# A change to a kernel

A Trainium2 kernel in raw Bass. Each change is traced through the code before it is run; then its result is given, and at the end why.

## The inputs

From the reference program:

~~~python
D_MODEL = 1024
BATCH = 1
SEQ = 256
DEPTH = 1
N_META = 16
CHUNK = 128
PAD_FRONT = CHUNK - N_META
D_MIX = D_MODEL
RET_HEADS = 4
RET_DK = D_MIX // 2 // RET_HEADS
RET_DV = D_MIX // 2 // RET_HEADS
MLSTM_HEADS = 4
MLSTM_DH = D_MIX // 2 // MLSTM_HEADS
CONV_K = 5
N_EXPERTS = 16
EC_CAPACITY = 2
D_FF = 128 * ((8 * D_MODEL // 3 + 127) // 128)
ROPE_BASE = 10000.0
EPS = 1e-6
NEG = -1e30
RET_QK = RET_HEADS * RET_DK
RET_V = RET_HEADS * RET_DV
ML_W = MLSTM_HEADS * MLSTM_DH
N_GATES = 4 * MLSTM_HEADS
PROJ_SIZES = (RET_QK, RET_QK, RET_V, RET_V, ML_W, ML_W, ML_W, ML_W, N_GATES)
PROJ_COLS = sum(PROJ_SIZES)
SPLIT_AT = tuple(int(s) for s in np.cumsum(PROJ_SIZES)[:-1])
CTX_LEN = 256
GRID_W = 64
H_A = 4
DK_A = 128
DV_A = 128
C_A = H_A * DV_A
SHORT_CONV = 5
CHUNK_2 = 64
H_B = 8
N_B = 64
C_B = H_B * N_B
LORA_W = 64
LORA_A = 64
LORA_G = 128
A_COLS = 4 * C_A + 4 * H_A
B_COLS = 3 * C_B + 2 * LORA_W + 2 * LORA_A + LORA_G
IN_COLS = A_COLS + B_COLS + 2 * D_MODEL
def setup_inputs(seed=0):
    out = dict(first_inputs(seed))
    for name, value in second_inputs(seed + 1).items():
        if name != "x":
            out[name + "_2"] = value
    return out
def setup_inputs(seed=0):
    import zlib
    import numpy as np
    out = dict(_drawn_inputs(seed))
    spreads = {}
    factors = {'conv_b': 4.911,
     'ada_b_2': 4.355,
     'norm_mix_g_2': 3.356,
     'norm_ffn_g_2': 2.678,
     'gdn_a_log_2': 3.359,
     'gdn_onorm_g_2': 6.382,
     'rwkv_w2_2': 5.988,
     'rwkv_a0_2': 5.411,
     'rwkv_k_k_2': 16.72,
     'rwkv_k_a_2': 3.621,
     'rwkv_lnx_g_2': 27.5,
     'rwkv_lnx_b_2': 180.083,
     'router_grp_b_2': 196.084,
     'router_exp_b_2': 22.429,
     'c_ctx_2': 2.819}
    for name, (base, spread) in spreads.items():
        noise = np.random.default_rng([zlib.crc32(name.encode()), seed]).standard_normal(out[name].shape)
        drawn = base * np.exp(spread * noise) if base else spread * noise
        out[name] = jnp.asarray(drawn.astype(out[name].dtype))
    for name, factor in factors.items():
        out[name] = (out[name] * factor).astype(out[name].dtype)
    return out
~~~

## The kernel

This version passes the check below. Parts that the changes do not touch are left out, as marked.

~~~python
from contextlib import ExitStack, contextmanager
import concourse.bass as bass
from concourse import mybir
import numpy as np
F32 = mybir.dt.float32
ALU = mybir.AluOpType
ACT = mybir.ActivationFunctionType
AX_X = mybir.AxisListType.X
P = 128
BANK = 512
D = 1024
KT = D // P
SEQ, N_META = 256, 16
TOKS = N_META + SEQ
# ... lines 15 to 18 left out
N_EXP, CAP = 16, 2 * TOKS // 16
SLOT = 64
PAIRS = N_EXP // 2
FF = 2816
FT = FF // P
RING, PIECE = 6, FF
# ... lines 25 to 31 left out
def param_columns():
    at, col = {}, 0
    for batch in PARAMS:
        for name, rows in batch:
            at[name] = col
            col += rows
    return at, col
CONSTS = [("ident", P), ("ones", P), ("half_ones", P), ("tri_le", P), ("tri_ge", P), ("tri_lt", P), ("tri_gt", P),
          ("iota", SLOT)]
CONSTS_A = [("rot", P), ("cos", TOKS), ("sin", TOKS), ("cosq", TOKS), ("sinq", TOKS), ("pos", TOKS), ("posj", 3)]
# ... lines 42 to 48 stand in the diff
    c = {
        "ident": np.eye(P), "ones": np.ones((P, P)), "half_ones": (row // 64 == colm // 64) * 1.0,
        "tri_le": (row <= colm) * 1.0, "tri_ge": (row >= colm) * 1.0,
# ... lines 52 to 54 left out
    half = P // 2
# ... lines 56 to 63 left out
    c["join"] = np.concatenate([*lower, *(m.T for m in lower)], 1) * 1.0
    twice = lambda m: np.concatenate([m[0:C7, 0:C7]] * 2, 0) * 1.0
    c["join7"] = np.concatenate([*(twice(m) for m in lower[:6]), *(twice(m.T) for m in lower[:6])], 1)
# ... lines 67 to 73 stand in the diff
    given, taken = {}, {}
    DBG = debug
    with ExitStack() as ctx:
        def sem(name):
            s = ctx.enter_context(nc.semaphore(name))
            given[name] = 0
            return s
# ... lines 81 to 86 left out
        def up(s, n=1):
            given[s.name] += n
            return n
        def due(eng, s, n=1):
            key = (str(eng.engine), s.name)
            taken[key] = taken.get(key, 0) + n
            return passed(eng, s) + taken[key]
        def own(eng, s):
            return passed(eng, s) + given[s.name]
# ... lines 96 to 110 left out
        def sb(name, cols):
            return ctx.enter_context(nc.sbuf_tensor(name, [P, cols], F32))
        ps = [ctx.enter_context(nc.psum_tensor(f"bank{i}", [P, BANK], F32)) for i in range(8)]
        ring = sb("ring", RING * PIECE)
        landed = [sem(f"slot{i}_landed") for i in range(RING)]
# ... lines 116 to 118 left out
        dve_order, act_order, pool_order = sem("dve_order"), sem("act_order"), sem("pool_order")
# ... lines 120 to 135 left out
        def column_pieces(w, c0, cols, halves=2):
            kts = KT // halves
            return [piece(w[h * kts * P:(h + 1) * kts * P, c0:c0 + cols].rearrange("(k p) c -> p k c", p=P),
                          kts * cols, "p (k c) -> p k c", {"k": kts}) for h in range(halves)]
        def rows_pieces(w, rows_at_once=2):
            n = w.shape[0] // P
            return [piece(w[i * P:min(i + rows_at_once, n) * P, :].rearrange("(k p) c -> p k c", p=P),
                          min(rows_at_once, n - i) * D, "p (k c) -> p k c", {"k": min(rows_at_once, n - i)})
                    for i in range(0, n, rows_at_once)]
        GC = sum(n for _, n in CONSTS)
        cst_all = sb("consts", GC)
        C = {}
        at = 0
        for name, n in CONSTS:
            C[name] = cst_all[:, at:at + n]
# ... lines 151 to 159 stand in the diff
            v = arena[:, top[0]:top[0] + cols]
            top[0] += cols
            assert top[0] <= arena.shape[1], top[0]
            return v.rearrange(shape, **names) if shape else v
        def pc(name, i):
            return prm[:, PCOL[name] + i:PCOL[name] + i + 1]
        mm = nc.tensor.matmul
        ACTV = nc.scalar.activation
        TT, TS, STT = nc.vector.tensor_tensor, nc.vector.tensor_scalar, nc.vector.scalar_tensor_tensor
        ident = C["ident"]
        h1 = ar(3 * D, "p (t d) -> p t d", t=3)
        mixer_floor = top[0]
        cst_a = ar(sum(n for _, n in CONSTS_A))
        at = 0
        for name, n in CONSTS_A:
            C[name] = cst_a[:, at:at + n]
# ... lines 176 to 221 left out
        def norm_act(act, src, tiles, buf=xn):
# ... lines 223 to 225 left out
            for t, (r, _) in enumerate(tiles):
                ACTV(ss[:r, t:t + 1], ss[:r, t:t + 1], ACT.Sqrt, scale=1.0 / D, bias=eps_col[:r, :]).then_inc(norm_std_ready, up(norm_std_ready))
                act.wait_ge(norm_std_ready, own(act, norm_std_ready))
        def norm_dve(dve, src, tiles, dst=xn):
            for t, (r, _) in enumerate(tiles):
# ... lines 231 to 234 left out
                signal = xn_ready if t == len(tiles) - 1 else dve_order
                ins.then_inc(signal, up(signal))
                dve.wait_ge(signal, own(dve, signal))
# ... lines 238 to 272 left out
        JOBS = [("mlstm", h) for h in range(H1)] + [("ret", h) for h in range(H1)]
# ... lines 274 to 278 left out
        def rows_product(pe, views, xT, tiles, base=0):
            n = sum(w.shape[1] for w, _, _, _ in views)
            at = 0
# ... lines 282 to 317 left out
        x_cur_ready, gate_done, hid_done, hid_turned, hidT_ready, y_read = (
# ... lines 319 to 343 left out
        def final_norm_dve(dve, src, dst):
            norm_dve(dve, src, TILES2, u2)
            for t in range(2):
                signal = final_ready if t else dve_order
# ... lines 348 to 351 left out
        x1 = h1[:, 1:3, :]
# ... lines 353 to 511 left out
        sgate_ready, merge_read, m_row_filled, m_row_read = (
            sem(n) for n in ("sgate_ready", "merge_read", "m_row_filled", "m_row_read"))
        top[0] = rwkv_floor
        N_GRP, PER_GRP = 4, 8
        N_EXP2, DE = N_GRP * PER_GRP, 256
        xn2 = ar(2 * D, "p (t d) -> p t d", t=2)
        m5_row = ar(D)
        g_out = ar(D)
        CAP2 = 64
        N_MORE = (2 * SEQ - N_EXP2) // CAP2
        N_TILES = N_EXP2 + N_MORE
        N_PAIRS2 = (N_TILES + 1) // 2
        GROUP = BANK // CAP2
# ... lines 525 to 534 stand in the diff
            C[name] = cst_d[:, at:at + n]
            at += n
        LG = N_GRP + N_EXP2
# ... lines 538 to 545 left out
        quad = ar(4 * 2, "p (n t) -> p n t", n=4)
        wt1, wt2 = quad[:, 2, :], quad[:, 3, :]
        mk1, mk2, mask, place, over = (ar(2 * N_EXP2, "p (t e) -> p t e", t=2) for _ in range(5))
        more, before, upto, delta = (ar(N_EXP2) for _ in range(4))
        owner, owner2 = (ar(N_MORE * N_EXP2, "p (j e) -> p j e", j=N_MORE) for _ in range(2))
        owner_f = ar(N_MORE)
        gsh = ar(2 * 2 * N_GROUPS2, "p (n t g) -> p n t g", n=2, t=2)
# ... lines 553 to 561 stand in the diff
        def moe_piece(e, which):
            w = (A["moe_w_gate_2"], A["moe_w_up_2"], A["moe_w_down_2"])[which].rearrange("g e k f -> (g e) k f")
            return w[bass.ds(e, 1), :, :].rearrange("o (k p) c -> p (o k) c", p=P)
        moe_order = []
        for i in range(N_PAIRS2):
# ... lines 567 to 572 stand in the diff
            n = moe_at[tau, which]
            k = n % len(moe_slots)
            pe.wait_ge(tile_landed[k], tile_count0[k] + 16 * (n // len(moe_slots) + 1))
# ... lines 576 to 580 left out
        summed_ready, out_ready = sem("summed_ready"), sem("out_ready")
        block = ctx.enter_context(nc.Block())
        @block.sync
        def _(sp):
# ... lines 585 to 602 left out
            def issue(lo, hi):
                for n in range(lo, hi):
                    src, view, k, _ = pieces[n]
                    if n >= RING:
                        sp.wait_ge(piece_used, n - RING + 1)
# ... lines 608 to 617 left out
            with looped(sp, LOOPS, PER) as i:
                for b in range(2):
                    for j in range(EXPERT_PIECES):
# ... lines 621 to 625 left out
                        sp.wait_ge(piece_used, i * PER["piece_used"] + n - RING + 1)
# ... lines 627 to 648 left out
            for dst, src in ((router_w[:, :, 0:N_GRP], A["router_grp_2"].rearrange("(k p) e -> p k e", p=P)),
# ... lines 650 to 654 left out
                sp.dma_start(dst, src).then_inc(moe_landed, up(moe_landed, 16))
            owner_of = {}
            for n, (tau, which) in enumerate(moe_order):
# ... lines 658 to 660 left out
                elif which == 0:
                    if tau == N_EXP2:
                        sp.wait_ge(owners_ready, due(sp, owners_ready))
# ... lines 664 to 676 left out
        def _(pool):
# ... lines 678 to 681 left out
            for i in range(8):
                kind = "q" if i < 4 else ""
                dst = (rqT if i < 4 else rkT)[:, i % 4, :]
                nc.gpsimd.tensor_tensor(dst, rot_in[:, i, :], C["cos" + kind], ALU.mult).then_inc(cos_done, up(cos_done))
# ... lines 686 to 688 left out
            for n, (kind, h) in enumerate(JOBS):
                for d in range(2 if kind == "mlstm" else 0):
                    for j, (r, off) in enumerate(TILES):
                        w = weights2[2 * (n % 2) + d][:r, j, off:off + r]
                        pool.wait_ge(masks_asked, due(pool, masks_asked))
                        nc.gpsimd.tensor_tensor(w, w, C["tri_le" if d == 0 else "tri_ge"][:r, :r], ALU.mult).then_inc(masks_done, up(masks_done))
# ... lines 695 to 703 left out
            nc.gpsimd.memset(xsT[:, N_EXP:N_EXP + 2], 0.0).then_inc(pool_order, up(pool_order))
# ... lines 705 to 710 left out
            with looped(pool, LOOPS, PER) as i:
                for b in range(2):
                    pool.wait_ge(piece_used, after_piece(i, b, 2 * KT - 1))
                    nc.gpsimd.tensor_copy(x_cur[b].unsqueeze(1), xsT[:, bass.ds(2 * i + b + 2, 1)]).then_inc(x_cur_ready, up(x_cur_ready))
# ... lines 715 to 728 left out
            for n in range(NC7):
                for d in range(2):
                    pool.wait_ge(ll_copied, due(pool, ll_copied))
                    for s0, s1 in ((0, 1), (1, 5)):
                        full = [P, s1 - s0, 4, C7]
                        nc.gpsimd.tensor_tensor(steps7[d][:, s0:s1], ll[d][:, 1].unsqueeze(1).to_broadcast(full),
                                                join7[:, 1 - d, s0 + 1:s1 + 1].unsqueeze(2).to_broadcast(full), ALU.mult).then_inc(steps7_ready, up(steps7_ready))
                        pool.wait_ge(steps7_ready, own(pool, steps7_ready))
            pool.drain().then_inc(phase_ended, 1)
            pool.wait_ge(phase_ended, phase_end(pool))
            pool.drain().then_inc(phase_ended, 1)
# ... lines 740 to 745 stand in the diff
            act.wait_ge(pad_ready, due(act, pad_ready))
            norm_act(act, h1, TILES)
            ACTV(tmp8, lgam, ACT.Abs).then_inc(act_order, up(act_order))
# ... lines 749 to 796 left out
            for n, (kind, h) in enumerate(JOBS):
                for d in range(2 if kind == "mlstm" else 1):
                    for j, (r, off) in enumerate(TILES):
# ... lines 800 to 802 left out
                        ACTV(w, w, ACT.Exp, scale=-1.0 if kind == "mlstm" else 1.0).then_inc(exps_ready, up(exps_ready))
# ... lines 804 to 829 left out
            act.drain().then_inc(y_read, up(y_read))
            with looped(act, LOOPS, PER) as i:
                for b in range(2):
                    for c, at, n in HID_BANKS:
# ... lines 834 to 837 left out
                        ACTV(hid[0:CAP, at:at + n], ps[c][0:CAP, 0:n], ACT.Silu).then_inc(silu_done, up(silu_done))
# ... lines 839 to 842 left out
                    last.then_inc(y_read, up(y_read))
# ... lines 844 to 959 left out
            def products7_act(n):
                for d in range(2):
                    act.wait_ge(prod7, due(act, prod7))
                    ACTV(ll[d].rearrange("p m q c -> p (m q c)"), ps[4 * d][:, :], ACT.Copy).then_inc(ll_copied, up(ll_copied))
# ... lines 964 to 972 left out
            for n in range(NC7):
                level7_act(0)
                for d in range(2):
                    act.wait_ge(turned7, due(act, turned7))
                    ACTV(bkT[d].rearrange("p m q c -> p (m q c)"), ps[4 * d + 3][:, :], ACT.Copy).then_inc(bkT_copied, up(bkT_copied))
                level7_act(1)
                for d in range(2):
                    act.wait_ge(u0_filled, due(act, u0_filled))
                    ACTV(u0[d], first7(4 * d + 2), ACT.Copy).then_inc(u0_copied, up(u0_copied))
                for i in (2, 3, 4):
                    level7_act(i)
                for d in range(2):
                    act.wait_ge(u7_filled, due(act, u7_filled))
                    ACTV(u7[d], first7(4 * d + 2), ACT.Copy, scale=-1.0).then_inc(u7_copied, up(u7_copied))
# ... lines 987 to 1005 left out
            act.wait_ge(m_row_filled, due(act, m_row_filled))
            for b in range(2):
                last = ACTV(mod_row[:, b * BANK:(b + 1) * BANK], ps[4 + b][:, :], ACT.Copy)
# ... lines 1009 to 1012 left out
            norm_act(act, x1, TILES2, xn2)
            act.wait_ge(m_row_filled, due(act, m_row_filled))
            for b in range(2):
                last = ACTV(m5_row[:, b * BANK:(b + 1) * BANK], ps[2 + b][:, :], ACT.Copy)
# ... lines 1017 to 1019 left out
            ACTV(gp, gp, ACT.Exp).then_inc(exp_ready, up(exp_ready))
            act.wait_ge(exp_ready, own(act, exp_ready))
# ... lines 1022 to 1038 stand in the diff
            nc.vector.memset(eps_col, EPS).then_inc(dve_order, up(dve_order))
            dve.wait_ge(dve_order, own(dve, dve_order))
            nc.vector.memset(small[:, 47:48], 1e-5 * 64).then_inc(dve_order, up(dve_order))
# ... lines 1042 to 1051 left out
            nc.vector.tensor_copy(prm[:, :], ps[7][:, 0:n_params]).then_inc(products_read, up(products_read))
            dve.wait_ge(products_read, own(dve, products_read))
            dve.wait_ge(softplus_out, due(dve, softplus_out))
            STT(lgam, lgam, 0.0, tmp8, ALU.min, ALU.subtract).then_inc(dve_order, up(dve_order))
            dve.wait_ge(dve_order, own(dve, dve_order))
            for k in range(KT):
                dve.wait_ge(xnT_ready, due(dve, xnT_ready))
                TS(uT[:, k, :], ps[k][:, 0:TOKS], pc("mix_norm_g", k), None, ALU.mult).then_inc(dve_order, up(dve_order))
# ... lines 1060 to 1062 left out
            for c in range(8):
                if c % 4 == 0:
                    dve.wait_ge(proj_read, due(dve, proj_read, 5 if c == 0 else 1))
                TS(qkm[:, c, :], conv_in[:, c, 0:TOKS], pc("conv_w", c), pc("conv_b", c), ALU.mult, ALU.add).then_inc(dve_order, up(dve_order))
                dve.wait_ge(dve_order, own(dve, dve_order))
                for j in range(1, 5):
                    signal = conv_in_ready if j == 4 else dve_order
                    STT(qkm[:, c, :], conv_in[:, c, j:j + TOKS], pc("conv_w", 8 * j + c), qkm[:, c, :], ALU.mult, ALU.add).then_inc(signal, up(signal))
                    dve.wait_ge(signal, own(dve, signal))
            dve.wait_ge(proj_ready, due(dve, proj_ready))
            for d in range(2):
                TS(lf_row, ps[2 + d][0:4, 0:TOKS], bias4[:, 2 + d:3 + d], None, ALU.add).then_inc(softplus_in, up(softplus_in))
                dve.wait_ge(softplus_in, own(dve, softplus_in))
                dve.wait_ge(softplus_out, due(dve, softplus_out))
                STT(lf_row, lf_row, 0.0, em_row(d), ALU.min, ALU.subtract).then_inc(dve_order, up(dve_order))
# ... lines 1078 to 1080 left out
                STT(g_row(d), ps[d][0:4, 0:TOKS], bias4[:, d:d + 1], b_row, ALU.add, ALU.subtract).then_inc(dve_order, up(dve_order))
# ... lines 1082 to 1088 left out
            for i in range(8):
                kind = "q" if i < 4 else ""
# ... lines 1091 to 1093 left out
                TT(part, ps[i][:, 0:TOKS], C["sin" + kind], ALU.mult).then_inc(dve_order, up(dve_order))
# ... lines 1095 to 1104 left out
            TS(tmp8, lgam, -1.0, None, ALU.mult).then_inc(dve_order, up(dve_order))
            dve.wait_ge(dve_order, own(dve, dve_order))
            def weigh(n):
                kind, h = JOBS[n]
# ... lines 1109 to 1111 left out
                for d in ways:
                    for j, (r, off) in enumerate(TILES):
                        c0, c1 = reach(j, d) if kind == "mlstm" else (0, TOKS)
                        w = weights2[2 * (n % 2) + d][:r, j, c0:c1]
                        if kind == "mlstm":
                            TS(w, ps[3 + d][:r, c0:c1], gate_cols[:r, j, 4 * d + h:4 * d + h + 1], 0.0, ALU.subtract, ALU.max).then_inc(exps_asked, up(exps_asked))
                            dve.wait_ge(exps_asked, own(dve, exps_asked))
                        else:
                            back = weights2[2 * (n % 2) + 1][:r, j, :]
                            TS(w, C["pos"][:r, :], C["posj"][:r, j:j + 1], 0.0, ALU.subtract, ALU.max).then_inc(dve_order, up(dve_order))
                            dve.wait_ge(dve_order, own(dve, dve_order))
                            TS(back, C["pos"][:r, :], C["posj"][:r, j:j + 1], 0.0, ALU.subtract, ALU.min).then_inc(dve_order, up(dve_order))
                            dve.wait_ge(dve_order, own(dve, dve_order))
                            TS(w, w, lgam[:r, h:h + 1], None, ALU.mult).then_inc(dve_order, up(dve_order))
                            dve.wait_ge(dve_order, own(dve, dve_order))
                            STT(w, back, tmp8[:r, 4 + h:5 + h], w, ALU.mult, ALU.add).then_inc(exps_asked, up(exps_asked))
# ... lines 1128 to 1130 left out
                for d in ways:
                    for j, (r, off) in enumerate(TILES):
# ... lines 1133 to 1135 left out
                        if kind == "mlstm":
                            STT(w[:, c0:c1], ps[j][:r, c0:c1], float(P) ** -0.5, w[:, c0:c1], ALU.mult, ALU.mult).then_inc(masks_asked, up(masks_asked))
# ... lines 1138 to 1144 left out
            def gather_heads(n):
                kind, h = JOBS[n]
# ... lines 1147 to 1209 left out
            for t, (r, _) in enumerate(TILES):
                for half in range(2):
                    cols = slice(half * BANK, (half + 1) * BANK)
                    signal = x_ready if (t, half) == (2, 1) else dve_order
# ... lines 1214 to 1306 left out
            for t, (r, _) in enumerate(TILES):
                for half in range(2):
                    cols = slice(half * BANK, (half + 1) * BANK)
                    signal = x_ready if (t, half) == (2, 1) else dve_order
# ... lines 1311 to 1338 left out
            for b in gdn_in:
# ... lines 1340 to 1342 left out
                signal = pad_ready2 if b is gdn_in[1] else dve_order
# ... lines 1344 to 1490 left out
            for b in shift_in:
                nc.vector.memset(b[:, :, :, 0:1], 0.0).then_inc(dve_order, up(dve_order))
                dve.wait_ge(dve_order, own(dve, dve_order))
                signal = pads7 if b is shift_in[1] else dve_order
# ... lines 1495 to 1645 left out
            for c in range(NCL):
# ... lines 1647 to 1661 left out
                for h in range(2):
                    rows = slice(C7 * h, C7 * (h + 1))
                    ins = TT(blocks(yx7, h), y[rows], var7[rows].unsqueeze(2).to_broadcast([C7, 4, C7]), ALU.mult)
                    signal = y7_ready if h else dve_order
# ... lines 1666 to 1700 left out
            for t in range(2):
                for half in range(2):
                    cols = slice(half * BANK, (half + 1) * BANK)
# ... lines 1704 to 1706 left out
                    TT(x1[:, t, cols], x1[:, t, cols], v, ALU.add).then_inc(dve_order, up(dve_order))
# ... lines 1708 to 1710 left out
            STT(gains2, mods[:, 4 * KT:5 * KT, 0], 1.0, prm[:, PCOL["norm_ffn_g_2"]:PCOL["norm_ffn_g_2"] + KT], ALU.add, ALU.mult).then_inc(dve_order, up(dve_order))
            dve.wait_ge(dve_order, own(dve, dve_order))
            norm_dve(dve, x1, TILES2, xn2)
            for k in range(KT):
                dve.wait_ge(xnT_ready, due(dve, xnT_ready))
                TS(tT[:, k, :], ps[k][:, 0:SEQ], gains2[:, k:k + 1], mods[:, 3 * KT + k, 0:1], ALU.mult, ALU.add).then_inc(tT_ready, up(tT_ready))
                dve.wait_ge(tT_ready, own(dve, tT_ready))
            dve.wait_ge(moe_landed, due(dve, moe_landed, 96))
            dve.wait_ge(logits_ready, due(dve, logits_ready))
            wide_t = lambda v, n: v.unsqueeze(2).to_broadcast([P, 2, n])
            def first_of(dst, cnt, v, best, n):
                TT(dst, v, wide_t(best, n), ALU.is_equal).then_inc(dve_order, up(dve_order))
# ... lines 1723 to 1727 left out
                TS(cnt, cnt, 1.0, None, ALU.is_equal).then_inc(dve_order, up(dve_order))
# ... lines 1729 to 1731 left out
            TT(logits, ps[0][:, 0:2 * LG].rearrange("p (t e) -> p t e", t=2), router_b.unsqueeze(1).to_broadcast([P, 2, LG]), ALU.add).then_inc(dve_order, up(dve_order))
            dve.wait_ge(dve_order, own(dve, dve_order))
            lgrp = logits[:, :, 0:N_GRP]
            nc.vector.tensor_reduce(gmax, lgrp, AX_X, ALU.max).then_inc(dve_order, up(dve_order))
# ... lines 1736 to 1739 left out
            nc.vector.tensor_reduce(psel, gp, AX_X, ALU.add).then_inc(dve_order, up(dve_order))
# ... lines 1741 to 1745 left out
            nc.vector.tensor_reduce(psel, gp, AX_X, ALU.max).then_inc(dve_order, up(dve_order))
            dve.wait_ge(dve_order, own(dve, dve_order))
            first_of(gsel, gcnt, gp, psel, N_GRP)
            TT(comb, logits[:, :, N_GRP:LG].rearrange("p t (g e) -> p t g e", g=N_GRP),
                 gsel.unsqueeze(3).to_broadcast([P, 2, N_GRP, PER_GRP]), ALU.mult).then_inc(dve_order, up(dve_order))
# ... lines 1751 to 1755 left out
            nc.vector.tensor_reduce(max1, ing, AX_X, ALU.max).then_inc(dve_order, up(dve_order))
            dve.wait_ge(dve_order, own(dve, dve_order))
            first_of(sel1, ecnt, ing, max1, PER_GRP)
            STT(rest, sel1, -3.0e38, ing, ALU.mult, ALU.add).then_inc(dve_order, up(dve_order))
            dve.wait_ge(dve_order, own(dve, dve_order))
            nc.vector.tensor_reduce(max2, rest, AX_X, ALU.max).then_inc(dve_order, up(dve_order))
            dve.wait_ge(dve_order, own(dve, dve_order))
            first_of(sel2, ecnt, rest, max2, PER_GRP)
            TT(wt2, max2, max1, ALU.subtract).then_inc(exp_asked, up(exp_asked))
# ... lines 1765 to 1771 left out
            TT(mask, mk1, mk2, ALU.add).then_inc(mask_ready, up(mask_ready))
            dve.wait_ge(mask_ready, own(dve, mask_ready))
            dve.wait_ge(exp_ready, due(dve, exp_ready))
            TS(wt1, wt2, 1.0, None, ALU.add).then_inc(dve_order, up(dve_order))
            dve.wait_ge(dve_order, own(dve, dve_order))
            nc.vector.reciprocal(wt1, wt1).then_inc(dve_order, up(dve_order))
            dve.wait_ge(dve_order, own(dve, dve_order))
            TT(wt1, wt1, psel, ALU.mult).then_inc(dve_order, up(dve_order))
            dve.wait_ge(dve_order, own(dve, dve_order))
            TT(wt2, wt2, wt1, ALU.mult).then_inc(dve_order, up(dve_order))
            dve.wait_ge(dve_order, own(dve, dve_order))
            over_t = lambda v: v.unsqueeze(1).to_broadcast([P, 2, N_EXP2])
            dve.wait_ge(place_filled, due(dve, place_filled))
            counts = ps[1][:, 2 * N_EXP2:3 * N_EXP2]
            nc.vector.tensor_copy(place, ps[1][:, 0:2 * N_EXP2].rearrange("p (t e) -> p t e", t=2))
            TS(more, counts, float(CAP2), None, ALU.is_gt).then_inc(dve_order, up(dve_order))
            dve.wait_ge(dve_order, own(dve, dve_order))
            for j in (2, 3):
                STT(more, counts, float(j * CAP2), more, ALU.is_gt, ALU.add).then_inc(dve_order, up(dve_order))
                dve.wait_ge(dve_order, own(dve, dve_order))
            nc.vector.tensor_tensor_scan(upto, C["ones"][:, 0:N_EXP2], more, 0.0, ALU.mult, ALU.add).then_inc(dve_order, up(dve_order))
            TS(over, place, float(CAP2), None, ALU.is_ge)
# ... lines 1794 to 1796 left out
            TS(delta, before, float(CAP2), float((N_EXP2 - 1) * CAP2), ALU.mult, ALU.add).then_inc(dve_order, up(dve_order))
            TT(place, place, over_t(C["e64"]), ALU.add)
            dve.wait_ge(dve_order, own(dve, dve_order))
            TT(delta, delta, C["e64"], ALU.subtract).then_inc(dve_order, up(dve_order))
# ... lines 1801 to 1803 left out
            TT(place, place, over, ALU.add).then_inc(dve_order, up(dve_order))
            dve.wait_ge(dve_order, own(dve, dve_order))
            TT(mk1, mk1, place, ALU.mult)
# ... lines 1807 to 1814 stand in the diff
            def choose_dve(g):
                n = group_cols(g)
                for t in range(2):
                    last = TS(oh[g % 2][:, t, 0:n], C["iota5"][:, 0:n], gsh[:, 0, t, g:g + 1], None, ALU.is_equal)
                last.then_inc(dve_order, up(dve_order))
                dve.wait_ge(dve_order, own(dve, dve_order))
                for t in range(2):
                    last = STT(oh[g % 2][:, t, 0:n], C["iota5"][:, 0:n], gsh[:, 1, t, g:g + 1], oh[g % 2][:, t, 0:n], ALU.is_equal, ALU.add)
                last.then_inc(onehot_ready, up(onehot_ready))
            def gathered_dve(g, k):
                n = group_cols(g)
                dve.wait_ge(banks_filled, due(dve, banks_filled))
                TS(xg[g % 2][:, k, 0:n], ps[gather_bank(g, k)][:, 0:n], gains2[:, k:k + 1], mods[:, 3 * KT + k, 0:1],
# ... lines 1828 to 1832 left out
            by_tile = lambda v: v.unsqueeze(1).to_broadcast([P, N_MORE, N_EXP2])
            nth = C["iota"][:, 0:N_MORE].unsqueeze(2).to_broadcast([P, N_MORE, N_EXP2])
# ... lines 1835 to 1838 left out
            dve.wait_ge(dve_order, own(dve, dve_order))
            TT(owner, owner, by_tile(C["iota"][:, 0:N_EXP2]), ALU.mult).then_inc(dve_order, up(dve_order))
            dve.wait_ge(dve_order, own(dve, dve_order))
# ... lines 1842 to 1848 stand in the diff
                TT(hid2[0:CAP2, 0:n], hid2[0:CAP2, 0:n], ps[4][CAP2:2 * CAP2, 0:n], ALU.mult).then_inc(hid_done, up(hid_done))
                if g + 1 < N_GROUPS2:
# ... lines 1851 to 1880 stand in the diff
                dve.wait_ge(out_ready, own(dve, out_ready))
        @block.tensor
        def _(pe):
            pe.wait_ge(inputs_landed, due(pe, inputs_landed, 16 * n_inputs_a))
            for i, batch in enumerate(PARAMS):
                n = sum(m for _, m in batch)
                at = PCOL[batch[0][0]]
                last = nc.tensor.transpose(ps[7][:, at:at + n], prm_rows[i][0:n, :], ident[:n, :n])
# ... lines 1889 to 1907 left out
            for i in range(8):
                mm(ps[i][:, 0:TOKS], C["rot"], rot_in[:, i, :], start=True, stop=True).then_inc(products_ready, up(products_ready))
# ... lines 1910 to 1916 left out
            def products(n):
                kind, h = JOBS[n]
# ... lines 1919 to 1927 left out
            def mix(n):
                kind, h = JOBS[n]
                if n >= 1:
                    pe.wait_ge(mixed_read, due(pe, mixed_read))
                pe.wait_ge(masks_done if kind == "mlstm" else weights_ready, due(pe, masks_done if kind == "mlstm" else weights_ready, 6 if kind == "mlstm" else 3))
# ... lines 1933 to 2004 left out
            with looped(pe, LOOPS, PER) as i:
# ... lines 2006 to 2009 left out
                for b in range(2):
# ... lines 2011 to 2032 left out
                    for j in range(FT // 2):
                        w = wait_piece(b, 2 * KT + j)
                        for f in range(2):
                            for row in (0, SLOT):
                                at = f * D + (row // SLOT) * BANK
# ... lines 2038 to 2052 left out
            for u in range(2):
                rows = slice(64 * u, 64 * u + 2)
                for g in range(12):
                    for q in range(2):
                        at = 4 * g + 2 * q
# ... lines 2058 to 2241 left out
            def level7_pe(n, i):
# ... lines 2243 to 2255 left out
                for d in range(2):
                    pe.wait_ge(p7_ready, due(pe, p7_ready))
                    for q in range(4):
# ... lines 2259 to 2262 left out
                        at = 4 + q if i < 4 else q
# ... lines 2264 to 2271 left out
            for n in range(NC7):
# ... lines 2273 to 2299 left out
                for d in range(2):
# ... lines 2301 to 2304 left out
                    for q in range(4):
                        at = slice(q * C7, (q + 1) * C7)
# ... lines 2307 to 2312 left out
                    if c >= NCL:
                        for q in range(4):
                            at = slice((4 + q) * C7, (5 + q) * C7)
# ... lines 2316 to 2352 left out
            def row_of_columns_pe(pe, base, j):
# ... lines 2354 to 2356 left out
                last.then_inc(m_row_filled, up(m_row_filled))
# ... lines 2358 to 2369 left out
            pe.wait_ge(moe_landed, due(pe, moe_landed, 96))
            pe.wait_ge(tT_ready, due(pe, tT_ready, KT))
# ... lines 2372 to 2376 left out
            pe.wait_ge(mask_ready, due(pe, mask_ready))
            mm(ps[1][:, 0:N_EXP2], C["tri_lt"], mask[:, 0], start=True, stop=True)
            mm(ps[1][:, N_EXP2:2 * N_EXP2], C["ones"], mask[:, 0], start=True, stop=False)
            mm(ps[1][:, N_EXP2:2 * N_EXP2], C["tri_lt"], mask[:, 1], start=False, stop=True)
# ... lines 2381 to 2392 stand in the diff
                for t in range(2):
# ... lines 2394 to 2415 stand in the diff
                if i:
                    pe.wait_ge(hid_turned, due(pe, hid_turned, 0))
                for m, tau in enumerate(tiles_of(i)):
                    weights = [wait_tile(pe, tau, which) for which in (0, 1)]
                    for k in range(KT):
                        x = xg[g % 2][:, k, tau % GROUP * CAP2:(tau % GROUP + 1) * CAP2]
                        for which in range(2):
                            last = mm(ps[4][CAP2 * which:CAP2 * (which + 1), m * DE:(m + 1) * DE], x, weights[which][:, k, :],
# ... lines 2424 to 2429 left out
                for f in range(2):
                    for m, tau in enumerate(tiles_of(i)):
                        last = mm(ps[4][:, f * P + m * CAP2:f * P + (m + 1) * CAP2], hid2[0:CAP2, m * DE + f * P:m * DE + (f + 1) * P],
# ... lines 2433 to 2439 stand in the diff
                pe.wait_ge(hid_turned, due(pe, hid_turned))
                downs = [wait_tile(pe, tau, 2) for tau in tiles_of(i)]
                for f in range(2):
                    for half in range(2):
                        for m, w in enumerate(downs):
                            last = mm(ps[6 + half][CAP2 * m:CAP2 * (m + 1), :], hidT2[:, f, CAP2 * m:CAP2 * (m + 1)],
                                      w[:, f, half * BANK:(half + 1) * BANK], start=f == 0, stop=f == 1)
                            if f == 1 and half == 1:
# ... lines 2448 to 2454 stand in the diff
    from concourse.bass_utils import run_bass_kernel_spmd as _run
    nc = _bacc.Bacc("TRN2", target_bir_lowering=False, num_devices=1)
    arrays, args, consts = {}, {}, []
    for name, value in inputs.items():
# ... lines 2459 to 2461 left out
        args[name] = nc.dram_tensor(f"in_{name}", a.shape, F32, kind="ExternalInput").ap()
    for i, a in enumerate(constant_arrays()):
        arrays[f"const_{i}"] = a
        consts.append(nc.dram_tensor(f"const_{i}", a.shape, F32, kind="ExternalInput").ap())
    out = nc.dram_tensor("out", (SEQ, D), F32, kind="ExternalOutput").ap()
    build(nc, args, consts, out)
    r = _run(nc, [arrays], core_ids=[0])
    return r.results[0]["out"].reshape(1, SEQ, D)
~~~

## The check

Each version is built for the chip and then run in the instruction-level simulator with its race detector on. The run must end, and the outputs must be finite and agree with the reference within bounds. A version can fail by a data race, a semaphore race, a deadlock, NaN or inf, wrong values, a read of memory that it has not written, or a refusal by the build. The simulator fills memory that was never written with NaN and refuses most reads of bytes that still belong to an earlier tile.

## Change 1, to the kernel above

~~~diff
--- before.py
+++ after.py
@@ -42,7 +42,7 @@
 CONSTS_B = [("join", 14 * P)]
 C7 = 64
 CONSTS_C = [("join7", 12 * C7), ("tri7", 4 * C7), ("id7", C7)]
-CONSTS_D = [("iota5", BANK), ("e64", 32), ("slot_id", 20), ("g512", 5)]
+CONSTS_D = [("iota5", BANK), ("e64", 32), ("g512", 5)]
 def constant_arrays():
     i = np.arange(P)
     row, colm = i[:, None], i[None, :]
@@ -67,7 +67,7 @@
     c["tri7"] = np.concatenate([twice(c[n]) for n in ("tri_le", "tri_lt", "tri_ge", "tri_gt")], 1)
     c["id7"] = twice(c["ident"])
     along = lambda n, step: np.broadcast_to(step * np.arange(n), (P, n))
-    c |= {"iota5": along(BANK, 1), "e64": along(32, 64), "slot_id": along(20, P) + i[:, None], "g512": along(5, BANK)}
+    c |= {"iota5": along(BANK, 1), "e64": along(32, 64), "g512": along(5, BANK)}
     return [np.concatenate([c[n] for n, _ in group], 1).astype(np.float32)
             for group in (CONSTS, CONSTS_A, CONSTS_B, CONSTS_C, CONSTS_D)]
 def build(nc, A, consts, out, debug=None):
@@ -151,9 +151,11 @@
             at += n
         PCOL, n_params = param_columns()
         prm = sb("params", n_params)
-        arena = sb("arena", 53215 - RING * PIECE - GC - n_params - 64)
+        arena = sb("arena", 53215 - RING * PIECE - GC - n_params - 72)
         small = sb("small", 48)
         owners = ctx.enter_context(nc.sbuf_tensor("owners", [P, 8], mybir.dt.int32))
+        y_at = ctx.enter_context(nc.sbuf_tensor("y_at", [P, 4], mybir.dt.uint32))
+        y_rows = nc.dram_tensor("y_rows", (20 * P, D), F32, kind="Internal").ap()
         eps_col = small[:, 0:1]
         top = [0]
         def ar(cols, shape=None, **names):
@@ -525,10 +527,9 @@
         N_GROUPS2 = (N_TILES + GROUP - 1) // GROUP
         xg = [ar(KT * BANK, "p (k s) -> p k s", k=KT) for _ in range(2)]
         oh = [ar(2 * BANK, "p (t s) -> p t s", t=2) for _ in range(2)]
-        hid2, hidT2, wtmp = ar(2 * DE), ar(2 * P, "p (f s) -> p f s", f=2), ar(SEQ)
-        wT = [ar(SEQ) for _ in range(2)]
+        hid2, hidT2 = ar(2 * DE), ar(2 * P, "p (f s) -> p f s", f=2)
         y2 = [ar(D) for _ in range(2)]
-        grow = ar(4 * SEQ, "p (n t) -> p n t", n=4)
+        picked = xg[1].rearrange("p k s -> p (k s)").rearrange("p (n t d) -> p n t d", n=2, t=2)
         cst_d = ar(sum(n for _, n in CONSTS_D))
         at = 0
         for name, n in CONSTS_D:
@@ -553,9 +554,10 @@
         moe_slots = [ring[:, k * 2048:(k + 1) * 2048] for k in range(8)] + [ar(2048) for _ in range(2)]
         tT = u2x_lat
         N_PHASES_M = N_PHASES_R2 + 2
-        moe_landed, tT_ready, mask_ready, place_filled, quad_ready, rows_filled, rows_copied, owners_ready, y2_ready, wT_ready, added = (
-            sem(n) for n in ("moe_landed", "tT_ready", "mask_ready", "place_filled", "quad_ready", "rows_filled", "rows_copied",
-                             "owners_ready", "y2_ready", "wT_ready", "added"))
+        moe_landed, tT_ready, mask_ready, place_filled, y_at_ready, owners_ready, y2_ready, y_written0, y_written1, picked_landed = (
+            sem(n) for n in ("moe_landed", "tT_ready", "mask_ready", "place_filled", "y_at_ready",
+                             "owners_ready", "y2_ready", "y_written0", "y_written1", "picked_landed"))
+        y_written = [y_written0, y_written1]
         m5_ready, moe_used = sem("m5_ready"), sem("moe_used")
         tile_landed = landed + [sem(f"tile{k}_landed") for k in range(RING, len(moe_slots))]
         tile_count0 = [16 * n for n in slot_count] + [0] * (len(moe_slots) - RING)
@@ -567,6 +569,7 @@
             tiles = [tau for tau in (2 * i, 2 * i + 1) if tau < N_TILES]
             moe_order += [(tau, which) for tau in tiles for which in (0, 1)] + [(tau, 2) for tau in tiles]
         moe_at = {piece_: n for n, piece_ in enumerate(moe_order)}
+        y_read_before = 1 + N_EXP
         def tiles_of(i):
             return [tau for tau in (2 * i, 2 * i + 1) if tau < N_TILES]
         def wait_tile(pe, tau, which):
@@ -740,6 +743,17 @@
             pool.wait_ge(phase_ended, phase_end(pool))
             pool.drain().then_inc(phase_ended, 1)
             pool.wait_ge(phase_ended, phase_end(pool))
+            for i in range(N_PAIRS2):
+                pool.wait_ge(y_read, y_read_before + i + 1)
+                pool.wait_ge(y2_ready, due(pool, y2_ready))
+                nc.gpsimd.dma_start(y_rows[i * P:(i + 1) * P, :], y2[i % 2]).then_inc(y_written[i % 2], up(y_written[i % 2], 16))
+            pool.wait_ge(y_at_ready, due(pool, y_at_ready))
+            for w in y_written:
+                pool.wait_ge(w, own(pool, w))
+            for n in range(2):
+                for t in range(2):
+                    nc.gpsimd.indirect_dma_start(picked[:, n, t, :], None, y_rows[:, :],
+                                                 bass.IndirectOffsetOnAxis(ap=y_at[:, 2 * n + t:2 * n + t + 1], axis=0)).then_inc(picked_landed, up(picked_landed, 16))
         @block.scalar
         def _(act):
             act.wait_ge(inputs_landed, due(act, inputs_landed, 16 * n_inputs_a))
@@ -1022,17 +1036,15 @@
             act.wait_ge(exp_asked, due(act, exp_asked))
             ACTV(wt2, wt2, ACT.Exp).then_inc(exp_ready, up(exp_ready))
             act.wait_ge(exp_ready, own(act, exp_ready))
-            act.wait_ge(rows_filled, due(act, rows_filled))
-            for b in range(2):
-                last = ACTV(grow[:, 2 * b:2 * b + 2, :].rearrange("p n t -> p (n t)"), ps[b][:, :], ACT.Copy)
-            last.then_inc(rows_copied, up(rows_copied))
             for i in range(N_PAIRS2):
                 n = DE * len(tiles_of(i))
                 act.wait_ge(moe_used, moe_at[tiles_of(i)[-1], 1] + 1)
                 ACTV(hid2[0:CAP2, 0:n], ps[4][0:CAP2, 0:n], ACT.Silu).then_inc(silu_done, up(silu_done))
                 act.wait_ge(moe_used, moe_at[tiles_of(i)[-1], 2] + 1)
+                if i >= 2:
+                    act.wait_ge(y_written[i % 2], 16 * (i // 2))
                 ACTV(y2[i % 2][:, 0:BANK], ps[6][:, :], ACT.Copy).then_inc(y_read, up(y_read))
-            act.wait_ge(summed_ready, due(act, summed_ready))
+            act.wait_ge(summed_ready, due(act, summed_ready, 2))
             norm_act(act, x1, TILES2, xn2)
         @block.vector
         def _(dve):
@@ -1807,8 +1819,8 @@
             TT(mk2, mk2, place, ALU.mult).then_inc(dve_order, up(dve_order))
             dve.wait_ge(dve_order, own(dve, dve_order))
             nc.vector.tensor_reduce(quad[:, 0, :], mk1, AX_X, ALU.add)
-            nc.vector.tensor_reduce(quad[:, 1, :], mk2, AX_X, ALU.add).then_inc(quad_ready, up(quad_ready))
-            dve.wait_ge(quad_ready, own(dve, quad_ready))
+            nc.vector.tensor_reduce(quad[:, 1, :], mk2, AX_X, ALU.add).then_inc(dve_order, up(dve_order))
+            dve.wait_ge(dve_order, own(dve, dve_order))
             TT(gsh, quad[:, 0:2, :].unsqueeze(3).to_broadcast([P, 2, 2, N_GROUPS2]),
                C["g512"].unsqueeze(1).unsqueeze(1).to_broadcast([P, 2, 2, N_GROUPS2]), ALU.subtract).then_inc(dve_order, up(dve_order))
             dve.wait_ge(dve_order, own(dve, dve_order))
@@ -1842,7 +1854,7 @@
             nc.vector.tensor_reduce(owner_f, owner, AX_X, ALU.add).then_inc(dve_order, up(dve_order))
             dve.wait_ge(dve_order, own(dve, dve_order))
             nc.vector.tensor_copy(owners[:, 0:N_MORE], owner_f).then_inc(owners_ready, up(owners_ready))
-            dve.wait_ge(rows_copied, due(dve, rows_copied))
+            nc.vector.tensor_copy(y_at[:, 0:4], quad[:, 0:2, :].rearrange("p n t -> p (n t)")).then_inc(y_at_ready, up(y_at_ready))
             for i in range(N_PAIRS2):
                 g, n = i // 4, DE * len(tiles_of(i))
                 dve.wait_ge(silu_done, due(dve, silu_done))
@@ -1851,30 +1863,25 @@
                     gathered_dve(g + 1, 2 * (i % 4))
                 dve.wait_ge(hidT_ready, due(dve, hidT_ready))
                 nc.vector.tensor_copy(hidT2, ps[4][:, 0:2 * P].rearrange("p (f s) -> p f s", f=2)).then_inc(hid_turned, up(hid_turned))
-                if i >= 2:
-                    dve.wait_ge(added, i - 1)
-                sid = C["slot_id"][:, i:i + 1]
-                STT(wT[i % 2], grow[:, 0, :], sid, grow[:, 2, :], ALU.is_equal, ALU.mult)
-                STT(wtmp, grow[:, 1, :], sid, grow[:, 3, :], ALU.is_equal, ALU.mult).then_inc(dve_order, up(dve_order))
-                dve.wait_ge(dve_order, own(dve, dve_order))
-                TT(wT[i % 2], wT[i % 2], wtmp, ALU.add).then_inc(wT_ready, up(wT_ready))
                 if g + 1 < N_GROUPS2:
                     gathered_dve(g + 1, 2 * (i % 4) + 1)
                 if i % 4 == 1 and g + 2 < N_GROUPS2:
                     choose_dve(g + 2)
                 dve.wait_ge(moe_used, moe_at[tiles_of(i)[-1], 2] + 1)
+                if i >= 2:
+                    dve.wait_ge(y_written[i % 2], 16 * (i // 2))
                 nc.vector.tensor_copy(y2[i % 2][:, BANK:D], ps[7][:, :]).then_inc(y2_ready, up(y2_ready))
-            dve.wait_ge(m_row_filled, due(dve, m_row_filled, 3))
             dve.wait_ge(m5_ready, due(dve, m5_ready))
+            dve.wait_ge(picked_landed, due(dve, picked_landed, 64))
             for t in range(2):
-                for half in range(2):
-                    cols = slice(half * BANK, (half + 1) * BANK)
-                    v = y2[t][:, 0:BANK]
-                    TT(v, ps[2 * t + half][:, :], m5_row[:, cols], ALU.mult).then_inc(dve_order, up(dve_order))
-                    dve.wait_ge(dve_order, own(dve, dve_order))
-                    signal = summed_ready if t and half else dve_order
-                    TT(x1[:, t, cols], x1[:, t, cols], v, ALU.add).then_inc(signal, up(signal))
-                    dve.wait_ge(signal, own(dve, signal))
+                TS(picked[:, 0, t, :], picked[:, 0, t, :], wt1[:, t:t + 1], None, ALU.mult).then_inc(dve_order, up(dve_order))
+                dve.wait_ge(dve_order, own(dve, dve_order))
+                STT(picked[:, 0, t, :], picked[:, 1, t, :], wt2[:, t:t + 1], picked[:, 0, t, :], ALU.mult, ALU.add).then_inc(dve_order, up(dve_order))
+                dve.wait_ge(dve_order, own(dve, dve_order))
+                TT(picked[:, 0, t, :], picked[:, 0, t, :], m5_row, ALU.mult).then_inc(dve_order, up(dve_order))
+                dve.wait_ge(dve_order, own(dve, dve_order))
+                TT(x1[:, t, :], x1[:, t, :], picked[:, 0, t, :], ALU.add).then_inc(summed_ready, up(summed_ready))
+                dve.wait_ge(summed_ready, own(dve, summed_ready))
             norm_dve(dve, x1, TILES2, xn2)
             for t in range(2):
                 TT(xn2[:, t, :], xn2[:, t, :], g_out, ALU.mult).then_inc(out_ready, up(out_ready))
@@ -2381,12 +2388,6 @@
             for t in range(2):
                 last = mm(ps[1][:, 2 * N_EXP2:3 * N_EXP2], C["ones"], mask[:, t], start=t == 0, stop=t == 1)
             last.then_inc(place_filled, up(place_filled))
-            pe.wait_ge(quad_ready, due(pe, quad_ready))
-            for n in range(4):
-                for t in range(2):
-                    at = n % 2 * SEQ + t * P
-                    last = mm(ps[n // 2][:, at:at + P], quad[:, n, t:t + 1].to_broadcast([P, P]), ident, start=True, stop=True)
-            last.then_inc(rows_filled, up(rows_filled))
             def gather_pe(g, k):
                 if k == 0:
                     pe.wait_ge(onehot_ready, due(pe, onehot_ready))
@@ -2394,22 +2395,11 @@
                     last = mm(ps[gather_bank(g, k)][:, 0:group_cols(g)], xn2[:, t, k * P:(k + 1) * P], oh[g % 2][:, t, 0:group_cols(g)],
                               start=t == 0, stop=t == 1)
                 last.then_inc(banks_filled, up(banks_filled))
-            def combine_pe(i):
-                pe.wait_ge(wT_ready, due(pe, wT_ready))
-                pe.wait_ge(y_read, due(pe, y_read))
-                pe.wait_ge(y2_ready, due(pe, y2_ready))
-                for t in range(2):
-                    for half in range(2):
-                        last = mm(ps[2 * t + half][:, :], wT[i % 2][:, t * P:(t + 1) * P], y2[i % 2][:, half * BANK:(half + 1) * BANK],
-                                  start=i == 0, stop=i == N_PAIRS2 - 1)
-                signal = added if i < N_PAIRS2 - 1 else m_row_filled
-                last.then_inc(signal, up(signal))
             for k in range(KT):
                 if k >= 3:
                     pe.wait_ge(banks_read, due(pe, banks_read))
                 gather_pe(0, k)
             pe.wait_ge(m5_ready, due(pe, m5_ready))
-            pe.wait_ge(rows_copied, due(pe, rows_copied))
             pe.wait_ge(banks_read, due(pe, banks_read, 3))
             for i in range(N_PAIRS2):
                 g = i // 4
@@ -2433,7 +2423,8 @@
                                   ident[0:CAP2, 0:CAP2], start=True, stop=True)
                 last.then_inc(hidT_ready, up(hidT_ready))
                 if i:
-                    combine_pe(i - 1)
+                    pe.wait_ge(y_read, due(pe, y_read))
+                    pe.wait_ge(y2_ready, due(pe, y2_ready))
                 if g + 1 < N_GROUPS2:
                     pe.wait_ge(banks_read, due(pe, banks_read))
                     gather_pe(g + 1, 2 * (i % 4) + 1)
@@ -2448,7 +2439,6 @@
                                 last.then_inc(moe_used, up(moe_used))
                 if g + 1 < N_GROUPS2:
                     pe.wait_ge(banks_read, due(pe, banks_read))
-            combine_pe(N_PAIRS2 - 1)
 def kernel(**inputs):
     import numpy as _np
     import concourse.bacc as _bacc
~~~

### Trace

1. Hunks in order.
 - CONSTS_D loses `slot_id` (20 columns), in both the list and the `c |=` dict.
 - The arena shrinks by 8 columns. `y_at` ([P,4] uint32) and DRAM `y_rows` (2560 x 1024) are added.
 - `wtmp`, `wT`, `grow` go. `picked` is a view of `xg[1]`.
 - Semaphores: `quad_ready`, `rows_filled`, `rows_copied`, `wT_ready`, `added` go; `y_at_ready`, `y_written0/1`, `picked_landed` come.
 - `y_read_before = 1 + N_EXP`.
 - Pool gets 20 stores of `y2` and four indirect gathers.
 - ACT loses the `grow` copies, gains a `y_written` wait, and waits for `summed_ready` by 2.
 - DVE: `quad_ready` becomes `dve_order`; `y_at` is filled; the wT work goes; the tail is rewritten.
 - PE loses the row broadcasts into ps[0], ps[1] and the combine into ps[0..3].

2. Sizes. N_EXP2 = 32, N_MORE = (512-32)//64 = 7, N_TILES = 39, N_PAIRS2 = 20, N_GROUPS2 = 5. `xg[1]` has KT*BANK = 4096 columns and `picked` needs 2*2*1024 = 4096, so the view fits. `y_rows` has 20*128 = 2560 rows; the greatest slot is 38*64+63 = 2495, in bounds.

3. Space. The reserve outside the arena rises from 64 to 72 columns, while the three small tensors rise from 48+8 = 56 to 60 columns. The slack goes from 8 to 12 columns (32 to 48 bytes). If each tensor were rounded to 32 bytes, `y_at` would take 8 columns: 64 of 72. Inside the arena 256+512+1024+20 = 1812 columns are freed against 8 lost. It fits.

4. Does a buffer that moved down collide with something? `y2` moves by 768 columns, `cst_d` by 1792. All these stand above `rwkv_floor`. The SP waits in front of the `cst_d` load and the ACT/DVE phase waits are left out, so their order cannot be read; nothing printed shows a collision.

5. `y_at`: `tensor_copy(y_at[:, 0:4], quad[:, 0:2, :]...)` has 4 elements on each side, order n then t, matching `y_at[:, 2*n+t : 2*n+t+1]`. The two reduces into quad 0 and 1 are followed by a `dve_order` wait on the second; the first is ahead of it on the same strict FIFO queue. Values are whole numbers below 2560 in fp32, exact in uint32. The Pool reads them only after `pool.wait_ge(y_at_ready, ...)`. DVE may write a uint32 SBUF operand; `owners` takes the same kind of copy into int32.

6. Is the slot number the row number? Before, `sid` for pair i was `along(20, P) + i[:, None]`, that is 128*i + partition. Pair i's store goes to rows `i*P:(i+1)*P` from partitions 0..127 of `y2`. The row is the same number, so token p of tile t picks the same expert output. The weights were `grow` rows 2 and 3, from quad 2 and 3; `wt1, wt2 = quad[:, 2, :], quad[:, 3, :]` are per token, and the tail uses `wt1[:, t:t+1]`, `wt2[:, t:t+1]`. First choice times wt1 plus second times wt2: the same sum.

7. Pool threshold on `y_read`. The Pool never took from it, and ACT is emitted later, so a fixed number is used. Printed ACT increments before the MoE: one from `act.drain().then_inc(y_read...)`, then one per b in the loop. With LOOPS = 8 pairs (PAIRS = N_EXP // 2; the line defining LOOPS is left out) that is 16, total 17 = 1 + N_EXP. Pair 0 then waits for 18, pair 10 for 28, pair 19 for 37, each reached by ACT's copy for that pair. An unseen increment in omitted ACT lines would alter this; none is printed.

8. Is the whole of `y2` ready at the store? ACT's half is covered by `y_read`, DVE's half by `y2_ready`, whose Pool count runs 1..20 against 20 DVE increments. For pair 19 only tile 38 is computed, so ps[6][64:128] and ps[7][64:128] still hold pair 18's results; they were written and are finite. Those rows (2496 up) are never picked.

9. Reuse of `y2`. Writers at i >= 2 wait `y_written[i % 2] >= 16 * (i // 2)`. i=2: 16, store 0. i=3: 16 on the other semaphore, store 1. i=10: 80, stores 0,2,4,6,8. i=19: 144, nine odd stores 1..17. The Trainium skill's DMA page warns that two DMAs in flight on one semaphore can fill each other's count. Here store i on a parity is issued only after the copies for i, which themselves waited for store i-2, so one store per semaphore is in flight. Closed by `dve.wait_ge(y_written[i % 2], 16 * (i // 2))` and its ACT twin.

10. Could this ring lock? PE at pair i waits for copies i-1; copies i-1 wait for `moe_used` of i-1 and store i-3; store i-3 waits for copies i-3. Every edge points to an earlier pair or to an earlier step of the same pair. The Pool's earlier phase waits precede its loop. No cycle.

11. PE's guards. With combine gone, `if i:` still waits `y_read` and `y2_ready` before pair i rewrites ps[6] and ps[7]: 19 waits for i = 1..19. PE no longer reads `y2`. The removed `quad_ready` wait ordered PE after DVE's reads of ps[1]; the next PE work is `gather_pe(0, 0)`, which waits `onehot_ready`, issued by DVE after `gsh`, itself computed from those reads. The `rows_copied` waits guarded ACT's reads of ps[0], ps[1], which no longer occur. `gather_bank` is left out but unchanged.

12. DVE's lost waits. `added` guarded `wT` only. `rows_copied` guarded `grow` only. `m_row_filled` by 3 guarded the combine banks; `m5_row` is still covered by `m5_ready`. `silu_done`, `hidT_ready` and `moe_used` waits remain, so `hid2` and `hidT2` are ordered as printed.

13. Does the gather into `xg[1]` meet a late reader? Odd groups are 1 and 3; group 3 is pairs 12..15. Group 4 goes to `xg[0]`. The Pool waits both `y_written` at `own` = 160, meaning all 20 stores landed. Store 19 follows DVE's `y2_ready`, which follows `moe_used` of pair 19; PE matmuls complete in program order, so pair 15's reads of `xg[1]` are over. DVE's own writes there are earlier on its queue. Ordered.

14. DRAM order: the DMA page says the same queue does not order dependent DMAs and asks for a wait on the first one's completion. `pool.wait_ge(w, own(pool, w))` for both semaphores does exactly that, and all 2560 rows are written. The gather is on GpSimd, where indirect DMAs belong. Its four transfers share `picked_landed`, but DVE waits for the full 64, so no partial count is trusted.

15. Tail: TS, STT, TT each wait on `dve_order` before the next reads the result; scalars and tensors all start at partition 0. `summed_ready` rises once per t, to 2, and ACT waits for 2 before `norm_act`. `norm_act` scratches `xn2`, whose PE gathers ended long before. `x1[:, t, :]` is 1024 columns, as is `m5_row`.

16. Weighing: no fault follows from the printed lines. The riskiest new access is the indirect read of `y_rows` into `picked` over `xg[1]`; the two `own(pool, w)` waits order it after every store and, through them, after every PE read. What remains open is the constant 17 behind `y_read_before` and the unseen phase waits around moved buffers. The forecast is that the version passes.

Verdict before the run: it passes the check (chance of passing: 83 in 100).

### Result

The version passed the check. It also gave the right result on a Trainium2 chip.

## Why change 1 passed

A near version failed with a semaphore race:

~~~text
SemaphoreRace: Activation (I-2329) waits for semaphore $240 y_written >= 16, which can be met by Pool (I-1198) (incremented it to 16) and also by Pool (I-1201) (incremented it to 32): on hardware the wait may pass after either.
~~~

From that version to this one:

~~~diff
--- before.py
+++ after.py
@@ -555,7 +555,8 @@
         tT = u2x_lat
         N_PHASES_M = N_PHASES_R2 + 2
-        moe_landed, tT_ready, mask_ready, place_filled, y_at_ready, owners_ready, y2_ready, y_written, picked_landed = (
+        moe_landed, tT_ready, mask_ready, place_filled, y_at_ready, owners_ready, y2_ready, y_written0, y_written1, picked_landed = (
             sem(n) for n in ("moe_landed", "tT_ready", "mask_ready", "place_filled", "y_at_ready",
-                             "owners_ready", "y2_ready", "y_written", "picked_landed"))
+                             "owners_ready", "y2_ready", "y_written0", "y_written1", "picked_landed"))
+        y_written = [y_written0, y_written1]
         m5_ready, moe_used = sem("m5_ready"), sem("moe_used")
         tile_landed = landed + [sem(f"tile{k}_landed") for k in range(RING, len(moe_slots))]
@@ -746,7 +747,8 @@
                 pool.wait_ge(y_read, y_read_before + i + 1)
                 pool.wait_ge(y2_ready, due(pool, y2_ready))
-                nc.gpsimd.dma_start(y_rows[i * P:(i + 1) * P, :], y2[i % 2]).then_inc(y_written, up(y_written, 16))
+                nc.gpsimd.dma_start(y_rows[i * P:(i + 1) * P, :], y2[i % 2]).then_inc(y_written[i % 2], up(y_written[i % 2], 16))
             pool.wait_ge(y_at_ready, due(pool, y_at_ready))
-            pool.wait_ge(y_written, own(pool, y_written))
+            for w in y_written:
+                pool.wait_ge(w, own(pool, w))
             for n in range(2):
                 for t in range(2):
@@ -1041,5 +1043,5 @@
                 act.wait_ge(moe_used, moe_at[tiles_of(i)[-1], 2] + 1)
                 if i >= 2:
-                    act.wait_ge(y_written, 16 * (i - 1))
+                    act.wait_ge(y_written[i % 2], 16 * (i // 2))
                 ACTV(y2[i % 2][:, 0:BANK], ps[6][:, :], ACT.Copy).then_inc(y_read, up(y_read))
             act.wait_ge(summed_ready, due(act, summed_ready, 2))
@@ -1868,5 +1870,5 @@
                 dve.wait_ge(moe_used, moe_at[tiles_of(i)[-1], 2] + 1)
                 if i >= 2:
-                    dve.wait_ge(y_written, 16 * (i - 1))
+                    dve.wait_ge(y_written[i % 2], 16 * (i // 2))
                 nc.vector.tensor_copy(y2[i % 2][:, BANK:D], ps[7][:, :]).then_inc(y2_ready, up(y2_ready))
             dve.wait_ge(m5_ready, due(dve, m5_ready))
~~~

The easiest place to break was the reuse of `y2[i % 2]`: pair i rewrites the buffer that the Pool's store of pair i-2 still reads. The near version counted all stores on one `y_written` and waited `16 * (i - 1)`. At i = 2 that is 16, meant for store 0. Store 1 goes out from the other `y2` buffer and nothing makes the Pool wait for store 0 first, so both are in flight on one semaphore. The message says just this: `y_written >= 16` "can be met by Pool (I-1198) ... and also by Pool (I-1201)"; likely stores 0 and 1. The Trainium skill's DMA page states the rule: one semaphore per in-flight slot, since a later DMA's early engine increments can fill an earlier one's count.

This version increments `y_written[i % 2]` and waits `16 * (i // 2)` in both ACT and DVE. Store i on a parity is issued only after `y_read` and `y2_ready` for pair i, whose copies waited for store i-2. So one store per semaphore is in flight and each threshold has one meaning. The final read of `y_rows` is ordered by `pool.wait_ge(w, own(pool, w))` on both semaphores, 160 each, after all 20 stores.

The trace in hindsight. The forecast was right, and step 9 decided it: it raised the shared-count hazard and closed it with the parity semaphores, the very lines that part this version from the near one. Recounted: i = 2 and 3 wait 16, i = 10 waits 80, i = 19 waits 144; ten stores per parity give 160.

Step 11 speaks of PE's guards, and PE's `rows_copied` wait did guard ACT's reads of ps[0] and ps[1]; DVE's wait on the same semaphore guarded `grow`, as step 12 says.

Step 7 assumed LOOPS = 8, whose defining line is left out, and step 4 left the phase waits around moved buffers open; step 11 left `gather_bank` unread. The pass settles the 17 and shows no collision in that run.

To carry over. When stores from a two-buffer ring are counted for buffer reuse, check whether two can be in flight on one semaphore; a threshold on it is safe only if each store that it does not count is ordered after the wait or after the stores that it counts.
